# A change to a kernel

A Trainium2 kernel in raw Bass. Each change is traced through the code before it is run; then its result is given, and at the end why.

## The inputs

From the reference program:

~~~python
D_MODEL = 1024
BATCH = 1
SEQ = 512
DEPTH = 2
HEAD_DIM = 64
N_GROUPS = 4
GROUP_WIDTH = D_MODEL // N_GROUPS
D_MIX = N_GROUPS * GROUP_WIDTH
A_Q_HEADS = GROUP_WIDTH // HEAD_DIM
A_KV_HEADS = 2
D_Q_HEADS = GROUP_WIDTH // HEAD_DIM
D_KV_HEADS = 2
B_HEADS = GROUP_WIDTH // HEAD_DIM
C_HEADS = GROUP_WIDTH // HEAD_DIM
CONV_WIDTH = 3
WINDOW = 128
BLOCK = 128
GRID_W = 64
AXIS_DIM = HEAD_DIM // 2
ROPE_THETA = 10000.0
D_FF = 4 * D_MODEL
LN_EPS = 1e-5
RMS_EPS = 1e-6
DN_ALPHA = (2 * DEPTH) ** 0.25
DN_BETA = (8 * DEPTH) ** -0.25
NEG_INF = -1e30
SPLIT_SIZES = (
    A_Q_HEADS * HEAD_DIM, A_KV_HEADS * HEAD_DIM, A_KV_HEADS * HEAD_DIM,
    GROUP_WIDTH, GROUP_WIDTH, GROUP_WIDTH,
    GROUP_WIDTH,
    D_Q_HEADS * HEAD_DIM, D_KV_HEADS * HEAD_DIM, D_KV_HEADS * HEAD_DIM,
)
D_IN_PROJ = 2048
kernel_name = 'hymba_style_hybrid_encoder'
_drawn_inputs = setup_inputs
def setup_inputs(seed: int = 0) -> dict:
    key = jax.random.key(seed)
    ks = jax.random.split(key, 16)
    f32 = jnp.float32
    nrm = lambda k, shape: jax.random.normal(k, shape, dtype=f32)
    return {
        'x': nrm(ks[0], (BATCH, SEQ, D_MODEL)),
        'ln_in_g': 1.0 + 0.02 * nrm(ks[1], (D_MODEL,)),
        'ln_in_b': 0.02 * nrm(ks[2], (D_MODEL,)),
        'w_in': nrm(ks[3], (DEPTH, D_MODEL, D_IN_PROJ)) * D_MODEL ** -0.5,
        'conv_w': nrm(ks[4], (DEPTH, CONV_WIDTH, GROUP_WIDTH)) * CONV_WIDTH ** -0.5,
        'sink': 0.5 * nrm(ks[5], (DEPTH, A_Q_HEADS)),
        'qn_g': 1.0 + 0.02 * nrm(ks[6], (DEPTH, HEAD_DIM)),
        'kn_g': 1.0 + 0.02 * nrm(ks[7], (DEPTH, HEAD_DIM)),
        'grp_g': 1.0 + 0.02 * nrm(ks[8], (DEPTH, D_MIX)),
        'w_out': nrm(ks[9], (DEPTH, D_MIX, D_MODEL)) * (D_MIX ** -0.5) * DN_BETA,
        'ln1_g': 1.0 + 0.02 * nrm(ks[10], (DEPTH, D_MODEL)),
        'ln1_b': 0.02 * nrm(ks[11], (DEPTH, D_MODEL)),
        'w1': nrm(ks[12], (DEPTH, D_MODEL, D_FF)) * (D_MODEL ** -0.5) * DN_BETA,
        'w2': nrm(ks[13], (DEPTH, D_FF, D_MODEL)) * (D_FF ** -0.5) * DN_BETA,
        'ln2_g': 1.0 + 0.02 * nrm(ks[14], (DEPTH, D_MODEL)),
        'ln2_b': 0.02 * nrm(ks[15], (DEPTH, D_MODEL)),
    }
def setup_inputs(seed=0):
    import zlib
    import numpy as np
    out = dict(_drawn_inputs(seed))
    spreads = {}
    factors = {'sink': 8.0, 'qn_g': 8.0, 'kn_g': 8.0, 'grp_g': 5.751}
    for name, (base, spread) in spreads.items():
        noise = np.random.default_rng([zlib.crc32(name.encode()), seed]).standard_normal(out[name].shape)
        drawn = base * np.exp(spread * noise) if base else spread * noise
        out[name] = __import__('jax').numpy.asarray(drawn.astype(out[name].dtype))
    for name, factor in factors.items():
        out[name] = (out[name] * factor).astype(out[name].dtype)
    return out
~~~

## The kernel

This version passes the check below. Parts that the changes do not touch are left out, as marked.

~~~python
import math
from contextlib import ExitStack
import numpy as np
import concourse.bass as bass
from concourse import mybir
F32 = mybir.dt.float32
F32R = mybir.dt.float32r
ALU = mybir.AluOpType
ACT = mybir.ActivationFunctionType
AX_X = mybir.AxisListType.X
P = 128
D_MODEL = 1024
SEQ = 512
DEPTH = 2
HEAD_DIM = 64
GROUP = 256
D_FF = 4 * D_MODEL
# ... lines 18 to 21 left out
LN_EPS = 1e-5
RMS_EPS = 1e-6
ALPHA = (2 * DEPTH) ** 0.25
A_HEADS = 4
TOK = SEQ // P
KT = D_MODEL // P
BANK = 512
# ... lines 29 to 33 left out
IN_BLOCKS = 2 * D_MODEL // (BLOCK // KT)
OUT_BLOCKS = 4
CHUNKS = D_FF // D_MODEL
# ... lines 37 to 57 left out
PER_LAYER = dict(
    w_hi=MLP0 + CHUNKS * CHUNK_OPERANDS, w_lo=MLP0 + CHUNKS * CHUNK_OPERANDS, w_sum=4 * CHUNKS, gained_hi=3, gained_lo=3, w_hi_part=2 * (PARTS - 1), w_lo_part=2 * (PARTS - 1), products=MLP_G0 + CHUNKS * CHUNK_G,
    turned=4 * TOK, h_hi=4 * TOK, h_lo=4 * TOK,
    stats=12, moments=6, row_sum=2, neg_mean=2, row_square=2, var_ready=8, rstd=8, centred=16, normed=16, rows=32,
# ... lines 62 to 69 left out
    added=4 * 8 + CHUNKS * CHUNK_ADDS, relu=32, hidden_square=32, hidden_sum=16 * CHUNKS, hidden_hi=12 * CHUNKS, hidden_lo=12 * CHUNKS,
# ... lines 71 to 107 left out
def build(nc, x_in, w_in, cols_in, rows_in, qk_gain_in, rope_in, dist_in, dft_in, head_dft_in, ident_first_in, out):
    ctx = ExitStack()
    with ctx:
        sems = {}
        def sem(name):
            sems[name] = ctx.enter_context(nc.semaphore(name))
            return sems[name]
# ... lines 115 to 124 left out
        x, _ = place("x", [P, TOK, D_MODEL])
# ... lines 126 to 150 left out
        pT = share("pT", [P, 2, BANK])
        y, at_y = place("y", [P, 2, SEQ])
        at_bz = rest[0] + 4 * (STAGES - 1) * BANK
        bz, _ = place("bz", [P, 2, SEQ], F32, at=at_bz)
        stage = share("stage", [P, STAGES, BANK])
# ... lines 156 to 169 left out
        freq, _ = place("freq", [P, 2, BANK], F32, at=at_sqd)
        head_square, _ = place("head_square", [P, GROUP], F32, at=at_sqd)
        sine, _ = place("sine", [P, 2, SEQ - HALF], F32, at=at_sqd + 4 * 2 * BANK)
        rows, at_rows = place("rows", [P, 2 * D_MODEL])
# ... lines 174 to 187 left out
        moments, _ = place("moments", [P, TOK, 2])
        row_sum, _ = place("row_sum", [P, 2])
        neg_mean, _ = place("neg_mean", [P, 2])
        row_square, _ = place("row_square", [P, 2])
        var_eps, _ = place("var_eps", [P, TOK])
        rstd, _ = place("rstd", [P, TOK])
# ... lines 194 to 200 left out
        sink_e, _ = place("sink_e", [P, 2, 4])
        den, _ = place("den", [P, 2, 4])
        inv, _ = place("inv", [P, 2, 4])
        head_ss, _ = place("head_ss", [P, 2])
        bank = [ctx.enter_context(nc.psum_tensor(f"bank{i}", [P, BANK], F32)) for i in range(8)]
        x_landed = [sem(f"x_landed{t}") for t in range(TOK)]
        x_half_landed = [sem(f"x_half_landed{n}") for n in range(2)]
        w_half_landed = [sem(f"w_half_landed{b}") for b in range(RAW)]
        first_kept = sem("first_kept")
        first_spread = sem("first_spread")
        w_landed = [sem(f"w_landed{s}") for s in range(RAW)]
        third_landed = sem("third_landed")
        ident_landed = sem("ident_landed")
# ... lines 214 to 219 stand in the diff
        def twice(heads):
            return heads.rearrange("p (h d) -> p h d", h=2).unsqueeze(2).to_broadcast([P, 2, 2, HEAD_DIM])
        def at_(l, name, n):
            return l * PER_LAYER[name] + n
        def wait(eng, l, name, n):
            eng.wait_ge(sems[name], at_(l, name, n))
        def turn_bank(which, t, half):
            return bank[2 * t + half if which else 4 + half]
        def first_row(which, half):
            return bank[(2, 6)[which] + half]
        def turned_half(which, t, half):
            place_in_h = (slice(None), slice(4 * half, 4 * half + 4), slice(t * P, (t + 1) * P))
            return turn_bank(which, t, half)[:].rearrange("p (c n) -> p c n", c=4), place_in_h
        def turned_quad(q):
            src = bank[4 + q % 2][:, GROUP:].rearrange("p (c n) -> p c n", c=2)
            g, t = 2 + q // 4, q % 4
            return src, (slice(None), slice(2 * g, 2 * g + 2), slice(t * P, (t + 1) * P))
        def operand(l, c, i):
            return l * PER_LAYER["w_lo"] + c * CHUNK_OPERANDS + (MLP0 + i)
# ... lines 239 to 244 left out
        def _(sp):
            def load_weights(b, half):
                c = slice(half * BLOCK // 2, (half + 1) * BLOCK // 2)
                sp.dma_start(w_raw[:, b, c], w_in[b, :, c]).then_inc((w_half_landed, w_landed)[half][b], 16)
            def load_tile(t):
                sp.dma_start(x[:, t, :], x_in[t]).then_inc(x_landed[t], 16)
            for n in range(2):
                c = slice(n * BANK, (n + 1) * BANK)
                sp.dma_start(x[:, 0, c], x_in[0, :, c]).then_inc(x_half_landed[n], 16)
# ... lines 254 to 260 left out
            sp.dma_start(rope[:], rope_in).then_inc(const_landed, 16)
            sp.dma_start(dist[:], dist_in).then_inc(const_landed, 16)
            sp.dma_start(dft[:], dft_in).then_inc(const_landed, 16)
            sp.dma_start(head_dft[:], head_dft_in).then_inc(const_landed, 16)
            with sp.Fori(0, DEPTH) as l:
                def load(b, s):
                    sp.dma_start(w_raw[:, s, :], w_in[bass.ds(l * BLOCKS + b, 1)].rearrange("a p n -> p (a n)")).then_inc(w_landed[s], 16)
                def load_third(b):
                    sp.dma_start(w_third[:], w_in[bass.ds(l * BLOCKS + b, 1)].rearrange("a p n -> p (a n)")).then_inc(third_landed, 16)
                with sp.If(l > 0):
                    wait(sp, l, "w_lo", 1)
                    sp.dma_start(rope[:], rope_in).then_inc(const_landed, 16)
                    sp.dma_start(dft[:], dft_in).then_inc(const_landed, 16)
                    sp.dma_start(head_dft[:], head_dft_in).then_inc(const_landed, 16)
                    sp.wait_ge(sems["products"], l * PER_LAYER["products"])
                    sp.dma_start(dist[:], dist_in).then_inc(const_landed, 16)
                for b in range(RAW, MLP0 + 2):
                    wait(sp, l, "w_lo", b - 1)
                    load(b, b % RAW)
                for c in range(CHUNKS):
                    b = MLP0 + c * CHUNK_BLOCKS
                    def split_up_to(i):
                        sp.wait_ge(sems["w_lo"], operand(l, c, i + 1))
# ... lines 284 to 294 left out
                    if c == 0:
                        wait(sp, l, "products", MLP_G0 + 2)
                        load_third(b + 6)
                    split_up_to(B22)
                    load_third(b + 7)
                    if c < CHUNKS - 1:
                        split_up_to(T3)
                        load(b + 9, 1)
                        split_up_to(B21)
                        load_third(b + 8)
                        split_up_to(T4)
                        load(b + 10, 0)
                with sp.If(l < DEPTH - 1):
                    sp.wait_ge(sems["w_lo"], operand(l, CHUNKS - 1, T3 + 1))
                    sp.dma_start(w_raw[:, 1, :], w_in[bass.ds((l + 1) * BLOCKS + 1, 1)].rearrange("a p n -> p (a n)")).then_inc(w_landed[1], 16)
                    sp.wait_ge(sems["w_lo"], operand(l, CHUNKS - 1, B21 + 1))
# ... lines 311 to 317 stand in the diff
        @block.tensor
        def _(pe):
            pe.wait_ge(ident_landed, 16)
            pe.wait_ge(const_set, 2)
            def three(dst, s_hi, s_lo, m_hi, m_lo, first, last):
                pe.matmul(dst, s_hi, m_hi, start=first, stop=False)
                pe.matmul(dst, s_hi, m_lo, start=False, stop=False)
                return pe.matmul(dst, s_lo, m_hi, start=False, stop=last)
            def turn_half(l, which, t, half):
                wait(pe, l, "normed", 2 * TOK * which + 2 * t + half + 1)
                for c in range(4):
                    ct = 4 * half + c
                    last = pe.transpose(turn_bank(which, t, half)[:, c * P:(c + 1) * P], x[:, t, ct * P:(ct + 1) * P], ident)
# ... lines 331 to 364 left out
            with pe.Fori(0, DEPTH) as l:
                def first_group(t, kt):
                    c = slice(t * P, (t + 1) * P)
                    return (bank[t][:], h_hi[:, kt, c], h_lo[:, kt, c], *w_cols(kt // 4, kt % 4, BANK, 0, BANK))
# ... lines 369 to 398 left out
                for t in range(TOK):
                    for kt in range(KT):
                        if t == 0 and kt % 4 == 0:
                            block_ready(l, 2 + kt // 4)
                        last = three(bank[4 + t][:], h_hi[:, kt, t * P:(t + 1) * P], h_lo[:, kt, t * P:(t + 1) * P],
                                     *w_cols(2 + kt // 4, kt % 4, BANK, 0, BANK), kt == 0, kt == KT - 1)
# ... lines 405 to 432 left out
                def scores(u):
# ... lines 434 to 442 left out
                    q, k = slice(qb * P, (qb + 1) * P), slice(k0 * P, k1 * P)
# ... lines 444 to 448 left out
                for ct in range(2):
# ... lines 450 to 454 left out
                    for odd in range(2):
                        c = slice(odd * SEQ // 2, (odd + 1) * SEQ // 2)
# ... lines 457 to 463 left out
                def side(k):
# ... lines 465 to 480 left out
                    elif item[0] == "w":
# ... lines 482 to 490 left out
                        for j in range(2):
                            c = 2 * g + j
                            last = three(b[:], mix_hi[:, c, t * P:(t + 1) * P], mix_lo[:, c, t * P:(t + 1) * P],
                                         *w_cols(IN_BLOCKS + g, j, D_MODEL, n * BANK, BANK), j == 0, j == 1)
# ... lines 495 to 564 left out
                def hidden(m, kt, t0, t1, first, last):
                    s_hi, s_lo = w_cols(m // 2, kt, 2 * P, (m % 2) * P, P)
                    c = slice(t0 * P, t1 * P)
# ... lines 568 to 576 left out
                def half_product(a, b, dst, t, kt, first):
                    q = slice(t * P, (t + 1) * P)
                    s_hi, s_lo = hid_hi[:, kt, a, q], hid_lo[:, kt, a, q]
                    m_hi, m_lo = w_cols(SLOT[b], kt, BANK, 0, BANK)
# ... lines 581 to 586 left out
                def halves(c, last_chunk):
                    def added(n):
                        pe.wait_ge(sems["added"], l * PER_LAYER["added"] + c * CHUNK_ADDS + (32 + n))
# ... lines 590 to 603 left out
                    for a, b, dst, first, n in ((S2, T2, 6, False, 1), (S4, B22, 4, False, 3), (A12, B21, 2, True, None),
                                                (S3, T3, 6, False, 5), (A22, T4, 6, False, 11)):
                        operand_ready(c, b)
                        for t in range(2):
                            if n is not None:
                                added(n + t)
                            for kt in range(HALF_KT):
                                if last_chunk and b == T4 and (t, kt) == (0, 3):
                                    with pe.If(l < DEPTH - 1):
# ... lines 613 to 635 left out
                def chunk(c, last_chunk):
                    for m in range(8):
                        if m in (2, 6, 7):
                            pe.wait_ge(sems["added"], l * PER_LAYER["added"] + c * CHUNK_ADDS + (32 - CHUNK_ADDS + {2: 10, 6: 13, 7: 14}[m]))
# ... lines 640 to 645 left out
        def _(act):
            act.dma_start(ident_first[:], ident_first_in).then_inc(ident_landed, 16)
            def split_part(l, b, part, raw=None):
                c = slice(part * PART, (part + 1) * PART)
                done = act.copy(w_hi[:, b % RING, c], (w_raw[:, b % RAW, :] if raw is None else raw)[:, c])
                done.then_inc(sems["w_hi" if part == PARTS - 1 else "w_hi_part"], 1)
            def split(l, b, released=None):
# ... lines 653 to 655 left out
                act.copy(w_hi[:, b % RING, :], w_raw[:, b % RAW, :]).then_inc(sems["w_hi"], 1)
            def split_gained_half(l, b, j, released):
                act.wait_ge(w_landed[b % RAW], l * (16 * LANDED[b % RAW]) + 16 * (b // RAW + 1))
                wait(act, l, "products", released)
                c, g = slice(j * D_MODEL, (j + 1) * D_MODEL), gain_column(b, j)
                act.activation(w_hi[:, b % RING, c], w_raw[:, b % RAW, c], ACT.Copy, scale=cols[:, g:g + 1])\
                   .then_inc(sems["w_hi" if j else "gained_hi"], 1)
            def stream_high(l, which, t, half):
                wait(act, l, "turned", 8 * which + 2 * t + half + 1)
                src, dst = turned_half(which, t, half)
                act.copy(h_hi[dst], src).then_inc(sems["h_hi"], 1)
            def split_in_chunk(l, c, i):
# ... lines 668 to 675 left out
                act.wait_ge(sems["products"], l * PER_LAYER["products"] + c * CHUNK_G + (MLP_G0 + RELEASED[i]))
                act.copy(w_hi[:, SLOT[i], :], raw_of(i)).then_inc(sems["w_hi"], 1)
            def split_of_next_chunk(l, c, i):
# ... lines 679 to 682 left out
                act.wait_ge(sems["products"], l * PER_LAYER["products"] + c * CHUNK_G + (MLP_G0 + NEXT_RELEASED[i]))
                act.copy(w_hi[:, SLOT[i], :], raw_of(CHUNK_OPERANDS + i)).then_inc(sems["w_hi"], 1)
# ... lines 685 to 700 left out
            for half in range(2):
                act.wait_ge(sems["centred"], 2 + half + 1)
                act.copy(rows[:, half * BANK:(half + 1) * BANK], first_row(0, half)[:]).then_inc(first_kept, 1)
            with act.Fori(0, DEPTH) as l:
# ... lines 705 to 709 left out
                for t in range(TOK):
# ... lines 711 to 714 left out
                    act.copy(dv[:, t, :], bank[t][:, QK:BANK]).then_inc(sems["dv_copied"], 1)
                split(l, 4, 4)
                split(l, 5, 4)
                for t in range(TOK):
                    wait(act, l, "products", 4 + t + 1)
                    act.copy(tk[:, t, :], bank[4 + t][:, 0:GROUP + P]).then_inc(sems["tk_copied"], 1)
                    act.copy(ak_twice[:, t, :].rearrange("p (h c d) -> p h c d", h=2, c=2),
                             twice(bank[4 + t][:, GROUP + P:BANK])).then_inc(sems["tk_copied"], 1)
                split(l, 6, 8)
                split(l, 7, 8)
                for j in range(2):
                    wait(act, l, "products", 8 + j + 1)
                    for kv in range(2):
                        own = slice(kv * HEAD_DIM, (kv + 1) * HEAD_DIM)
                        act.activation(aq[own, kv, j, :], bank[j][own, :], ACT.Copy, scale=HEAD_DIM ** -0.5).then_inc(sems["aq_hi"], 1)
                split(l, 8, 10)
                for j in range(2):
                    wait(act, l, "products", 10 + j + 1)
                    act.copy(bz[:, j, :], bank[2 + j][:]).then_inc(sems["bu_copied"], 1)
# ... lines 734 to 739 left out
                def mix_high(g, j, src):
                    c = 2 * g + j
                    act.activation(mix_hi[:, c, :], src, ACT.Copy, scale=cols[:, COL_GRP + c:COL_GRP + c + 1]).then_inc(sems["mix_hi"], 1)
                def exponents(u):
# ... lines 744 to 748 left out
                    if in_d:
                        wait(act, l, "prob_turned", u - STAGES + 1)
                        act.activation(stage[:, u % STAGES, 0:n], bank[u % 2][:, 0:n], ACT.Exp, bias=bias,
                                       scale=HEAD_DIM ** -0.5, accum_out=p_sum[:, quad, i:i + 1]).then_inc(sems["probs"], 1)
# ... lines 753 to 760 left out
                for kv in range(2):
                    wait(act, l, "qk_turned", kv + 1)
                    act.copy(ak_hi[:, kv, :], bank[2 + kv][:]).then_inc(sems["k_hi"], 1)
                wait(act, l, "conv_out", 2)
                square(1, bo[:, 1, :])
                for j in range(2):
                    wait(act, l, "qk_turned", 2 + j + 1)
                    act.copy(dq[:, j, :], bank[j][:]).then_inc(sems["dq_copied"], 1)
                def copy_frequencies(ct):
                    wait(act, l, "freq", ct + 1)
                    wait(act, l, "qk_roped", 2 * TOK)
                    act.copy(freq[:, ct, :], bank[4 + ct][:]).then_inc(sems["freq_copied"], 1)
# ... lines 773 to 779 left out
                for kv in range(2):
                    act.copy(dk_hi[:, kv, :], bank[6 + kv][:]).then_inc(sems["k_hi"], 1)
                exponents(1)
                for ct in range(2):
                    wait(act, l, "mixed", ct + 1)
                    act.copy(sine[:, ct, :], bank[4 + ct][:, HALF:SEQ]).then_inc(sems["sine_copied"], 1)
# ... lines 786 to 791 left out
                def mix_high_quad(q):
                    wait(act, l, "mix_turned", q + 1)
                    src, dst = turned_quad(q)
                    act.copy(mix_hi[dst], src).then_inc(sems["mix_hi"], 1)
                def split_half(b, half, released):
# ... lines 797 to 799 left out
                    c = slice(half * BLOCK // 2, (half + 1) * BLOCK // 2)
                    done = act.copy(w_hi[:, b % RING, c], w_raw[:, b % RAW, c])
                    if half == 1:
                        done.then_inc(sems["w_hi"], 1)
                def copy_turned(u):
# ... lines 805 to 808 left out
                    act.copy(pT[:, u % 2, 0:(k1 - k0) * P], bank[2 + u % 2][:, 0:(k1 - k0) * P]).then_inc(sems["prob_copied"], 1)
# ... lines 810 to 812 left out
                for p in range(PAIRS):
# ... lines 814 to 818 left out
                    if p in (0, 1):
# ... lines 820 to 822 left out
                        act.copy(mix_hi[:, 2 + p, :], co[:, p, :]).then_inc(sems["mix_hi"], 1)
# ... lines 824 to 827 left out
                    if p in (2, 4):
# ... lines 829 to 831 left out
                        act.copy(dq_even[:, j, :], dq[:, j, :]).then_inc(sems["dq_hi"], 1)
                        act.copy(dq_odd[:, j, :], dq[:, j, :]).then_inc(sems["dq_hi"], 1)
# ... lines 834 to 848 left out
                def chunk(c, last):
                    def squared(m):
                        act.wait_ge(sems["products"], l * PER_LAYER["products"] + c * CHUNK_G + (MLP_G0 + m + 1))
# ... lines 852 to 857 left out
                        act.activation(y[:, m % 2, :], bank[m][:], ACT.Relu, scale=ALPHA ** -0.5).then_inc(sems["relu"], 1)
# ... lines 859 to 861 left out
                    def first_quarter(i):
                        act.copy(hid_hi[:, i, A11, :], y[:, 0, 0:HALF_TOK]).then_inc(sems["hidden_hi"], 1)
                    def other_quarters(i):
                        act.copy(hid_hi[:, i, A12:A22 + 1, :], y[:, 1, :].rearrange("p (a n) -> p a n", a=2)).then_inc(sems["hidden_hi"], 1)
                    def sums(i):
                        act.wait_ge(sems["hidden_sum"], l * (16 * CHUNKS) + c * 16 + 4 * (i + 1))
                        act.copy(hid_hi[:, i, S1:S4 + 1, :], hid_sum[:]).then_inc(sems["hidden_hi"], 1)
# ... lines 869 to 889 left out
                def row_moments(t):
                    junk = y[:].rearrange("p a n -> p (a n)")
                    if t == 0:
                        wait(act, l, "hidden_lo", 12 * CHUNKS)
                    else:
                        wait(act, l, "row_square", t)
                    wait(act, l, "added", 32 + CHUNK_ADDS * (CHUNKS - 1) + 8 + t + 1)
                    act.activation(junk, x[:, t, :], ACT.Copy, accum_out=row_sum[:, t:t + 1]).then_inc(sems["row_sum"], 1)
                    wait(act, l, "row_sum", t + 1)
                    act.activation(neg_mean[:, t:t + 1], row_sum[:, t:t + 1], ACT.Copy, scale=-1.0 / D_MODEL).then_inc(sems["neg_mean"], 1)
                    wait(act, l, "neg_mean", t + 1)
                    act.activation(junk, x[:, t, :], ACT.Square, bias=neg_mean[:, t:t + 1], accum_out=row_square[:, t:t + 1])\
                       .then_inc(sems["row_square"], 1)
                def split_parts(b, raw):
# ... lines 904 to 909 stand in the diff
                    split_parts(0, w_third[:])
                row_moments(1)
                with act.If(l < DEPTH - 1):
                    act.wait_ge(w_landed[1], (l + 1) * (16 * LANDED[1]) + 16)
# ... lines 914 to 919 stand in the diff
            dve.memset(half_neg[:], -0.5).then_inc(const_set, 1)
            def split(l, b):
                wait(dve, l, "w_hi", b + 1)
                dve.tensor_tensor(w_lo[:, b % RING, :], w_raw[:, b % RAW, :], w_hi[:, b % RING, :].bitcast(F32),
                                  ALU.subtract).then_inc(sems["w_lo"], 1)
            def split_gained_half(l, b, j):
                if j:
                    wait(dve, l, "w_hi", b + 1)
                else:
                    wait(dve, l, "gained_hi", b - 9 + 1)
                c, g = slice(j * D_MODEL, (j + 1) * D_MODEL), gain_column(b, j)
                dve.scalar_tensor_tensor(out=w_lo[:, b % RING, c], in0=w_raw[:, b % RAW, c], scalar=cols[:, g:g + 1],
                                         in1=w_hi[:, b % RING, c].bitcast(F32), op0=ALU.mult, op1=ALU.subtract)\
# ... lines 933 to 953 left out
            def split_part(l, b, part):
# ... lines 955 to 959 left out
                c = slice(part * PART, (part + 1) * PART)
                raw = w_third[:] if b == 0 else w_raw[:, 1, :]
                dve.tensor_tensor(w_lo[:, b % RING, c], raw[:, c], w_hi[:, b % RING, c].bitcast(F32),
                                  ALU.subtract).then_inc(sems["w_lo" if last else "w_lo_part"], 1)
            def row_stats(t, n):
                dve.bn_stats(bn[:, t, n, :], x[:, t, n * BANK:(n + 1) * BANK]).then_inc(sems["stats"], 1)
            def variance(t, stats_done, moments_done, eps=LN_EPS / ALPHA ** 2):
                counted = dve.to_reg(stats_done)
                dve.wait_ge(x_landed[t] if t else x_half_landed[1], 16)
                dve.wait_ge(sems["stats"], counted)
                dve.bn_aggr(moments[:, t, :], bn[:, t, :, :].rearrange("p a b -> p (a b)")).then_inc(sems["moments"], 1)
                dve.wait_ge(sems["moments"], moments_done)
                dve.tensor_scalar(var_eps[:, t:t + 1], moments[:, t, 1:2], eps, None, ALU.add).then_inc(sems["var_ready"], 1)
            def variance_of_squares(l, t):
# ... lines 974 to 990 stand in the diff
                for half in range(2):
                    dve.wait_ge(sems["centred"], 8 * k + (2 * t + half + 1))
                    c = slice(half * BANK, (half + 1) * BANK)
                    dve.scalar_tensor_tensor(out=x[:, t, c], in0=x[:, t, c], scalar=rstd[:, t:t + 1],
                                             in1=rows[:, D_MODEL + half * BANK:D_MODEL + (half + 1) * BANK],
                                             op0=ALU.mult, op1=ALU.add).then_inc(sems["normed"], 1)
            def first_of_layer(l, t):
                return l * 6 + (4 + t + 1)
            def normalise_first(l, t):
                centre(2 * l + 1, t, first_of_layer(l, t))
                scale(2 * l + 1, t)
            def low_half(l, which, t, half):
# ... lines 1003 to 1008 left out
            def input_stats(t):
# ... lines 1010 to 1012 left out
                variance(t, 2 * t + 2, t + 1, LN_EPS)
            def first_norm(t):
                def row(which, half):
# ... lines 1016 to 1019 left out
                    return rows[:, half * BANK:(half + 1) * BANK]
                halves = [slice(half * BANK, (half + 1) * BANK) for half in range(2)]
                dve.wait_ge(sems["moments"], t + 1)
                for half, c in enumerate(halves):
                    dve.scalar_tensor_tensor(out=x[:, t, c], in0=x[:, t, c], scalar=moments[:, t, 0:1], in1=row(0, half),
                                             op0=ALU.subtract, op1=ALU.mult).then_inc(sems["centred"], 1)
                dve.wait_ge(sems["rstd"], t + 1)
                for half, c in enumerate(halves):
                    dve.wait_ge(sems["centred"], 2 * t + half + 1)
                    dve.scalar_tensor_tensor(out=x[:, t, c], in0=x[:, t, c], scalar=rstd[:, t:t + 1], in1=row(1, half),
                                             op0=ALU.mult, op1=ALU.add).then_inc(sems["normed"], 1)
# ... lines 1031 to 1033 left out
            variance(0, 2, 1, LN_EPS)
# ... lines 1035 to 1044 left out
            with dve.Fori(0, DEPTH) as l:
# ... lines 1046 to 1049 left out
                for t in range(TOK):
# ... lines 1051 to 1054 left out
                    dve.tensor_reduce(qk_ss[:, t, :], sqd[:, t % 2, :].rearrange("p (h d) -> p h d", h=QK_HEADS), AX_X, ALU.add)\
                       .then_inc(sems["qk_sum"], 1)
                    wait(dve, l, "qk_sum", t + 1)
                    dve.tensor_scalar(qk_ss[:, t, :], qk_ss[:, t, :], 1.0 / HEAD_DIM, RMS_EPS, ALU.mult, ALU.add)\
# ... lines 1059 to 1067 left out
                for t in range(TOK):
# ... lines 1069 to 1085 left out
                    dve.tensor_tensor(qkr[:, t, 0:GROUP], rope_a[:, 0:GROUP], rope_b[:, 0:GROUP], ALU.add).then_inc(sems["qk_roped"], 1)
                    dve.tensor_tensor(dk_twice[:, t, :].rearrange("p (h c d) -> p h c d", h=2, c=2),
                                      twice(rope_a[:, GROUP:QK]), twice(rope_b[:, GROUP:QK]), ALU.add).then_inc(sems["qk_roped"], 1)
                split(l, 6)
                split(l, 7)
                for j in range(2):
                    for kv in range(2):
                        own, other = slice(kv * HEAD_DIM, (kv + 1) * HEAD_DIM), slice((1 - kv) * HEAD_DIM, (2 - kv) * HEAD_DIM)
# ... lines 1094 to 1101 left out
                for odd, op in enumerate((ALU.add, ALU.subtract)):
                    dve.tensor_tensor(folded[:, 2 * odd:2 * odd + 2, :], tk[:, 0:2, 0:GROUP], tk[:, 2:4, 0:GROUP], op)\
                       .then_inc(sems["folded"], 1)
                for j in range(2):
# ... lines 1106 to 1113 left out
                    dve.scalar_tensor_tensor(out=o[:, 1:SEQ], in0=z[:, 0:SEQ - 1], scalar=tap[0], in1=o[:, 1:SEQ],
                                             op0=ALU.mult, op1=ALU.add).then_inc(sems["conv_step"], 1)
                    wait(dve, l, "conv_step", 4 * j + 3)
                    dve.scalar_tensor_tensor(out=o[:, 0:SEQ - 1], in0=z[:, 1:SEQ], scalar=tap[2], in1=o[:, 0:SEQ - 1],
                                             op0=ALU.mult, op1=ALU.add).then_inc(sems["conv_step"], 1)
# ... lines 1119 to 1133 left out
                def mean_square(dst, src, done):
                    dve.tensor_scalar(dst, src, ALPHA ** 2 / GROUP, ALPHA ** 2 * RMS_EPS, ALU.mult, ALU.add).then_inc(sems["square_mean"], 1)
                def scale_quad(q):
# ... lines 1137 to 1139 left out
                    if q < 4:
                        dve.tensor_tensor(den[:, b, :], p_sum[:, b, :], sink_e[:, b, :], ALU.add).then_inc(sems["denom"], 1)
# ... lines 1142 to 1160 left out
                def row_maximum(u):
                    in_d, j, kv, qb, k0, k1 = unit(u)
                    n = (k1 - k0) * P
                    sl = slice(u % 2, u % 2 + 1)
# ... lines 1165 to 1167 left out
                    if not in_d:
# ... lines 1169 to 1172 left out
                        dve.scalar_tensor_tensor(out=stage[:, u % STAGES, 0:n], in0=dist[:, d0:d0 + n], scalar=2.0 ** (-8.0 * (head + 1) / A_HEADS),
                                                 in1=bank[u % 2][:, 0:n], op0=ALU.mult, op1=ALU.add).then_inc(sems["biased"], 1)
# ... lines 1175 to 1187 left out
                def side(k):
# ... lines 1189 to 1194 left out
                    elif item[0] == "w":
# ... lines 1196 to 1201 left out
                        xs = x[:, t, n * BANK:(n + 1) * BANK]
                        dve.scalar_tensor_tensor(out=xs, in0=b[:], scalar=group_r[:, g, t:t + 1], in1=xs, op0=ALU.mult, op1=ALU.add)\
                           .then_inc(sems["added"], 1)
                        if g == 3:
                            wait(dve, l, "added", adds_before(k) + 1)
                            row_stats(t, n)
                            if n == 1:
                                variance(t, l * 12 + (8 + 2 * t + 2), first_of_layer(l, t))
# ... lines 1210 to 1214 left out
                for ct in range(2):
# ... lines 1216 to 1218 left out
                    dve.tensor_tensor(o[:, SEQ - 1:HALF - 1:-1], cosine[:, 1:HALF - 1], sine[:, ct, :], ALU.add).then_inc(sems["fourier_step"], 1)
# ... lines 1220 to 1255 left out
                def chunk(c, last):
# ... lines 1257 to 1264 left out
                    def other_quarters(i):
# ... lines 1266 to 1273 left out
                        sum_(S1, a21, quarter[A22], ALU.add, None)
# ... lines 1275 to 1278 left out
                        dve.tensor_tensor(hid_lo[:, i, A12:A22 + 1, :], y[:, 1, :].rearrange("p (a n) -> p a n", a=2),
                                          hid_hi[:, i, A12:A22 + 1, :].bitcast(F32), ALU.subtract).then_inc(sems["hidden_lo"], 1)
                        hidden_high(3 * i + 3)
                        dve.tensor_tensor(hid_lo[:, i, S1:S4 + 1, :], hid_sum[:], hid_hi[:, i, S1:S4 + 1, :].bitcast(F32),
                                          ALU.subtract).then_inc(sems["hidden_lo"], 1)
                    def add(n):
                        p, t = n // 2, n % 2
                        ready, dst, half, tile, before = ((1, 6, 0, 0, None), (3, 4, 1, 2, None), (5, 6, 1, 0, None), (7, 4, 1, 0, 4),
                                                          (9, 2, 0, 0, 0), (11, 6, 1, 2, 2), (13, 6, 0, 2, None))[p]
                        dve.wait_ge(sems["products"], l * PER_LAYER["products"] + c * CHUNK_G + (MLP_G0 + 8 + ready + t))
                        dve.wait_ge(sems["added"], l * PER_LAYER["added"] + c * CHUNK_ADDS + (32 if before is None else 32 + before + t + 1))
                        xs = x[:, tile + t, half * BANK:(half + 1) * BANK]
                        dve.tensor_tensor(xs, bank[dst + t][:], xs, ALU.add).then_inc(sems["added"], 1)
# ... lines 1292 to 1299 stand in the diff
                    low(W2)
                    first_quarter(0)
                    other_quarters(0)
                    low(W3)
                    first_quarter(1)
                    low(B11)
                    other_quarters(1)
                    sum_weights(l, c, T1)
                    first_quarter(2)
                    low(T1)
                    other_quarters(2)
                    sum_weights(l, c, T2)
                    first_quarter(3)
# ... lines 1313 to 1315 left out
                    add(0)
                    low(B22)
                    add(1)
                    add(2)
                    add(3)
# ... lines 1321 to 1323 left out
                    add(4)
                    add(5)
                    low(T4)
                    add(6)
                    add(7)
                    add(8)
                    add(9)
                    if not last:
                        add(10)
                        low(CHUNK_OPERANDS + W0)
                        add(11)
                        low(CHUNK_OPERANDS + W1)
                        add(12)
# ... lines 1337 to 1373 stand in the diff
        @block.gpsimd
        def _(pool):
            def load_params(l):
                pool.dma_start(cols[:], cols_in[bass.ds(l, 1)].rearrange("a p n -> p (a n)")).then_inc(sems["param"], 16)
                pool.dma_start(qk_gain[:], qk_gain_in[bass.ds(l, 1)].to_broadcast([P, QK])).then_inc(sems["param"], 16)
            def load_rows(k):
                pool.wait_ge(sems["normed"], 8 * k)
                pool.dma_start(rows[:], rows_in[bass.ds(k - 1, 1)].to_broadcast([P, 2 * D_MODEL])).then_inc(sems["rows"], 16)
            def power(dst, src, n):
                return pool.tensor_tensor(dst, src, half_neg[:, 0:n], ALU.pow)
            def layer_norm_rstd(k, t0=0, t1=TOK):
                for t in range(t0, t1):
                    pool.wait_ge(sems["var_ready"], 4 * k + (t + 1))
                    power(rstd[:, t:t + 1], var_eps[:, t:t + 1], 1).then_inc(sems["rstd"], 1)
# ... lines 1388 to 1391 left out
            def split_low_part(l, b, part):
# ... lines 1393 to 1397 left out
                c = slice(part * PART, (part + 1) * PART)
# ... lines 1399 to 1401 left out
            layer_norm_rstd(0, 0, 1)
            for part in range(2):
                split_low_part(0, 0, part)
            layer_norm_rstd(0, 1, 2)
# ... lines 1406 to 1409 left out
            layer_norm_rstd(0, 2, 3)
# ... lines 1411 to 1413 left out
            layer_norm_rstd(0, 3)
            with pool.Fori(0, DEPTH) as l:
# ... lines 1416 to 1418 left out
                for g in range(2):
                    wait(pool, l, "group_square", 2 * g + 2)
                    pool.tensor_tensor(sqg[:, 0, :], sqg[:, 0, :], sqg[:, 1, :], ALU.add).then_inc(sems["square_added"], 1)
# ... lines 1422 to 1428 left out
                for q in range(8):
                    g, t = q // 4, q % 4
                    if q >= 5:
                        layer_norm_rstd(2 * l + 1, q - 5, q - 4)
# ... lines 1433 to 1437 left out
                    wait(pool, l, "square_mean", 2 + q + 1)
                    power(group_r[:, 2 + g, t:t + 1], mean_sq[:, 2 + g, t:t + 1], 1).then_inc(sems["group_rstd"], 1)
                    if q == 0:
                        pool.dma_start(dq_even[HEAD_DIM:P, :, :], dq_lo[0:HEAD_DIM, :, :]).then_inc(sems["dq_moved"], 16)
                        pool.dma_start(dq_odd[0:HEAD_DIM, :, :], dq_lo[HEAD_DIM:P, :, :]).then_inc(sems["dq_moved"], 16)
                    if q == 2:
                        wait(pool, l, "w_lo", 12)
                        split_low(l, 12)
                    if q == 3:
                        load_rows(2 * l + 1)
                    if q == 4:
                        split_low(l, 13)
                layer_norm_rstd(2 * l + 1, TOK - 1)
# ... lines 1451 to 1457 stand in the diff
        w_out=w_out, ln1_g=ln1_g, ln1_b=ln1_b, w1=w1, w2=w2, ln2_g=ln2_g, ln2_b=ln2_b).items()}
    lane = np.arange(HEAD_DIM)
    heads = np.concatenate([head_of(j, kv) * HEAD_DIM + lane for j in range(2) for kv in range(2)])
    order = dict(a_q=0, a_k=256, a_v=384, b_u=512, b_gate=768, c_gate=1024, c_u=1280, d_q=1536, d_k=1792, d_v=1920)
    def columns(name, n, perm=None):
        return order[name] + (np.arange(n) if perm is None else perm)
    def tiles(w, n_rows, width):
        return w.reshape(n_rows, P, width).transpose(1, 0, 2).reshape(P, n_rows * width)
    weights = np.zeros((DEPTH * BLOCKS + RAW, P, BLOCK), np.float32)
    cols = np.empty((DEPTH + 1, P, N_COLS), np.float32)
    for l in range(DEPTH + 1):
        m = min(l, DEPTH - 1)
        grp = a["grp_g"][m].reshape(4, GROUP)
# ... lines 1471 to 1474 left out
    for l in range(DEPTH):
# ... lines 1476 to 1479 left out
        for i, c in enumerate(token_major):
            for j in range(2):
                blocks[2 * i + j] = tiles(w[j * 512:(j + 1) * 512, c], 4, BANK)
# ... lines 1483 to 1485 left out
        wo = a["w_out"][l].reshape(4, GROUP, D_MODEL)
        for i, g in enumerate([wo[1], wo[2], wo[0][heads], wo[3][heads]]):
            blocks[IN_BLOCKS + i] = tiles(g, 2, D_MODEL)
        for c in range(CHUNKS):
# ... lines 1490 to 1493 left out
            w2 = a["w2"][l][c * 1024:(c + 1) * 1024].reshape(HALF_KT, 2, P, 2, BANK)
            for i, (k, n) in enumerate(((0, 0), (0, 1), (1, 1), (1, 0))):
                blocks[first + 4 + i] = w2[:, k, :, n, :].transpose(1, 0, 2).reshape(P, BLOCK)
    rows = np.stack([np.concatenate([a[f"{n}_g"][l], a[f"{n}_b"][l]]) for l in range(DEPTH) for n in ("ln1", "ln2")])
    first = np.concatenate([a["ln_in_g"].reshape(KT, P).T, a["ln_in_b"].reshape(KT, P).T], axis=1)
    qk_gain = np.stack([np.concatenate([np.tile(a["qn_g"][l], 4), np.tile(a["kn_g"][l], 2)])
                        for l in list(range(DEPTH)) + [DEPTH - 1]])
# ... lines 1501 to 1517 left out
    for h in range(2):
        sl = slice(h * HEAD_DIM, (h + 1) * HEAD_DIM)
        head_dft[sl, 0, sl] = np.cos(turn) / np.sqrt(HEAD_DIM)
        head_dft[sl, 1, sl] = np.sin(turn) / np.sqrt(HEAD_DIM)
    return dict(x=a["x"].reshape(TOK, P, D_MODEL), weights=weights, cols=cols, rows=rows,
                qk_gain=qk_gain, rope=np.ascontiguousarray(rope), dist=dist, dft=np.ascontiguousarray(dft),
                head_dft=head_dft.astype(f32), ident_first=np.concatenate([np.eye(P, dtype=f32), first], axis=1))
def kernel(**inputs):
# ... lines 1526 to 1532 left out
    out = nc.dram_tensor("out_h", (TOK, P, D_MODEL), F32, kind="ExternalOutput").ap()
    build(nc, *args, out)
    result = run_bass_kernel_spmd(nc, [arrays], core_ids=[0])
    return result.results[0]["out_h"].reshape(1, SEQ, D_MODEL)
~~~

## The check

Each version is built for the chip and then run in the instruction-level simulator with its race detector on. The run must end, and the outputs must be finite and agree with the reference within bounds. A version can fail by a data race, a semaphore race, a deadlock, NaN or inf, wrong values, a read of memory that it has not written, or a refusal by the build. The simulator fills memory that was never written with NaN and refuses most reads of bytes that still belong to an earlier tile.

## Change 1, to the kernel above

~~~diff
--- before.py
+++ after.py
@@ -214,6 +214,9 @@
         const_landed = sem("const_landed")
         sem("table")
         const_set = sem("const_set")
+        gain_spread = sem("gain_spread")
+        last_scaled = sem("last_scaled")
+        last_normed = sem("last_normed")
         for name in PER_LAYER:
             sem(name)
         out_written = sem("out_written")
@@ -311,7 +314,10 @@
                     sp.dma_start(w_third[:], w_in[bass.ds((l + 1) * BLOCKS, 1)].rearrange("a p n -> p (a n)")).then_inc(third_landed, 16)
             for t in range(TOK):
                 for half in range(2):
-                    sp.wait_ge(sems["normed"], DEPTH * PER_LAYER["normed"] + 2 * t + half + 1)
+                    if t < TOK - 1:
+                        sp.wait_ge(last_normed, 2 * t + half + 1)
+                    else:
+                        sp.wait_ge(sems["normed"], (2 * DEPTH) * (2 * TOK) + half + 1)
                     c = slice(half * BANK, (half + 1) * BANK)
                     sp.dma_start(out[t, :, c], x[:, t, c]).then_inc(out_written, 16)
             sp.wait_ge(out_written, 2 * 16 * TOK)
@@ -904,6 +910,10 @@
                     wait(act, l + 1, "products", NEXT_RELEASED[b] - CHUNK_G)
                     for part in range(PARTS):
                         split_part(l + 1, b, part, raw)
+                with act.If(l > DEPTH - 2):
+                    act.wait_ge(sems["rows"], 16 * 2 * DEPTH)
+                    for half in range(2):
+                        act.copy(bank[half][:], rows[:, half * BANK:(half + 1) * BANK]).then_inc(gain_spread, 1)
                 row_moments(0)
                 with act.If(l < DEPTH - 1):
                     act.wait_ge(third_landed, (l + 1) * (48 * CHUNKS))
@@ -914,6 +924,12 @@
                     split_parts(1, w_raw[:, 1, :])
                     stream_high(l + 1, 0, 0, 0)
                     stream_high(l + 1, 0, 0, 1)
+            for t in range(TOK - 1):
+                act.wait_ge(sems["rstd"], 4 * 2 * DEPTH + t + 1)
+                for half in range(2):
+                    act.wait_ge(sems["centred"], 8 * 2 * DEPTH + 2 * t + half + 1)
+                    c = slice(half * BANK, (half + 1) * BANK)
+                    act.activation(x[:, t, c], x[:, t, c], ACT.Copy, scale=rstd[:, t:t + 1]).then_inc(last_scaled, 1)
         @block.vector
         def _(dve):
             dve.memset(ones[:], 1.0).then_inc(const_set, 1)
@@ -974,17 +990,21 @@
                 wait(dve, l, "row_square", t + 1)
                 dve.tensor_scalar(var_eps[:, t:t + 1], row_square[:, t:t + 1], 1.0 / D_MODEL, LN_EPS / ALPHA ** 2, ALU.mult, ALU.add)\
                    .then_inc(sems["var_ready"], 1)
-            def centre(k, t, moments_done=None):
+            def centre(k, t, moments_done=None, in_banks=False):
                 if moments_done is not None:
                     dve.wait_ge(sems["moments"], moments_done)
                 dve.wait_ge(sems["rows"], 16 * k)
                 for half in range(2):
                     c = slice(half * BANK, (half + 1) * BANK)
+                    row = rows[:, c]
+                    if in_banks:
+                        dve.wait_ge(gain_spread, half + 1)
+                        row = bank[half][:]
                     if moments_done is None:
-                        dve.scalar_tensor_tensor(out=x[:, t, c], in0=x[:, t, c], scalar=neg_mean[:, t:t + 1], in1=rows[:, c],
+                        dve.scalar_tensor_tensor(out=x[:, t, c], in0=x[:, t, c], scalar=neg_mean[:, t:t + 1], in1=row,
                                                  op0=ALU.add, op1=ALU.mult).then_inc(sems["centred"], 1)
                     else:
-                        dve.scalar_tensor_tensor(out=x[:, t, c], in0=x[:, t, c], scalar=moments[:, t, 0:1], in1=rows[:, c],
+                        dve.scalar_tensor_tensor(out=x[:, t, c], in0=x[:, t, c], scalar=moments[:, t, 0:1], in1=row,
                                                  op0=ALU.subtract, op1=ALU.mult).then_inc(sems["centred"], 1)
             def scale(k, t):
                 dve.wait_ge(sems["rstd"], 4 * k + (t + 1))
@@ -1292,8 +1312,8 @@
                     def stats_of(tile, half, after):
                         wait(dve, l, "added", 32 + CHUNK_ADDS * (CHUNKS - 1) + after + 1)
                         row_stats(tile, half)
-                    def variance_of_stats(t):
-                        variance(t, l * 12 + (16 + 2 * (t - 2) + 2), l * 6 + (8 + t - 1))
+                    def variance_of_stats(t, n_stats):
+                        variance(t, l * 12 + (16 + n_stats), l * 6 + (8 + t - 1))
                     def low(*operands):
                         for i in operands:
                             split_in_chunk(l, c, i)
@@ -1337,37 +1357,52 @@
                         add(13)
                         return
                     k = 2 * l + 2
-                    variance_of_squares(l, 0)
-                    centre(k, 0)
-                    scale(k, 0)
-                    add(10)
-                    stats_of(2, 1, 10)
-                    variance_of_squares(l, 1)
-                    centre(k, 1)
-                    add(11)
-                    scale(k, 1)
                     with dve.If(l < DEPTH - 1):
+                        variance_of_squares(l, 0)
+                        centre(k, 0)
+                        scale(k, 0)
+                        add(10)
+                        stats_of(2, 1, 10)
+                        variance_of_squares(l, 1)
+                        centre(k, 1)
+                        add(11)
+                        scale(k, 1)
                         stream_low(l + 1, 0, 0)
-                    add(12)
-                    stats_of(2, 0, 12)
-                    variance_of_stats(2)
-                    with dve.If(l < DEPTH - 1):
+                        add(12)
+                        stats_of(2, 0, 12)
+                        variance_of_stats(2, 2)
                         for part in range(PARTS):
                             split_part(l + 1, 0, part)
                         stream_low(l + 1, 0, 1)
-                    centre(k, 2, l * 6 + (8 + 1))
-                    with dve.If(l < DEPTH - 1):
+                        centre(k, 2, l * 6 + (8 + 1))
                         for part in range(PARTS):
                             split_part(l + 1, 1, part)
-                    stats_of(3, 1, 11)
-                    scale(k, 2)
-                    add(13)
-                    stats_of(3, 0, 13)
-                    variance_of_stats(3)
-                    centre(k, 3, l * 6 + (8 + 2))
-                    with dve.If(l < DEPTH - 1):
+                        scale(k, 2)
+                        stats_of(3, 1, 11)
+                        add(13)
+                        stats_of(3, 0, 13)
+                        variance_of_stats(3, 4)
                         stream_low(l + 1, 0, 2)
-                    scale(k, 3)
+                        centre(k, 3, l * 6 + (8 + 2))
+                        scale(k, 3)
+                    with dve.If(l > DEPTH - 2):
+                        variance_of_squares(l, 0)
+                        centre(k, 0, None, True)
+                        add(10)
+                        stats_of(2, 1, 10)
+                        variance_of_squares(l, 1)
+                        centre(k, 1, None, True)
+                        add(11)
+                        stats_of(3, 1, 11)
+                        add(12)
+                        stats_of(2, 0, 12)
+                        variance_of_stats(2, 3)
+                        centre(k, 2, l * 6 + (8 + 1), True)
+                        add(13)
+                        stats_of(3, 0, 13)
+                        variance_of_stats(3, 4)
+                        centre(k, 3, l * 6 + (8 + 2), True)
+                        scale(k, 3)
                 with dve.Fori(0, CHUNKS - 1) as c:
                     chunk(c, False)
                 chunk(CHUNKS - 1, True)
@@ -1451,7 +1486,24 @@
                 load_params(l + 1)
                 wait(pool, l, "hidden_lo", 12 * CHUNKS)
                 load_rows(2 * l + 2)
-                layer_norm_rstd(2 * l + 2)
+                with pool.If(l < DEPTH - 1):
+                    layer_norm_rstd(2 * l + 2)
+            pool.wait_ge(sems["rows"], 16 * 2 * DEPTH)
+            def add_offset(t, half):
+                pool.wait_ge(last_scaled, 2 * t + half + 1)
+                c = slice(half * BANK, (half + 1) * BANK)
+                pool.tensor_tensor(x[:, t, c], x[:, t, c], rows[:, D_MODEL + half * BANK:D_MODEL + (half + 1) * BANK],
+                                   ALU.add).then_inc(last_normed, 1)
+            layer_norm_rstd(2 * DEPTH, 0, 1)
+            add_offset(0, 0)
+            add_offset(0, 1)
+            layer_norm_rstd(2 * DEPTH, 1, 2)
+            add_offset(1, 0)
+            add_offset(1, 1)
+            layer_norm_rstd(2 * DEPTH, 2, 3)
+            add_offset(2, 0)
+            layer_norm_rstd(2 * DEPTH, 3)
+            add_offset(2, 1)
 def lay_out(x, ln_in_g, ln_in_b, w_in, conv_w, sink, qn_g, kn_g, grp_g, w_out, ln1_g, ln1_b, w1, w2, ln2_g, ln2_b):
     a = {k: np.asarray(v) for k, v in dict(
         x=x, ln_in_g=ln_in_g, ln_in_b=ln_in_b, w_in=w_in, conv_w=conv_w, sink=sink, qn_g=qn_g, kn_g=kn_g, grp_g=grp_g,
~~~

### Trace

1. Hunks in order.
   - Three semaphores are added: `gain_spread`, `last_scaled`, `last_normed`.
   - SP output waits: tiles 0 to 2 use `last_normed`, tile 3 uses `normed`.
   - ACT, last layer: copies `rows[:, 0:1024]` into `bank[0]` and `bank[1]`.
   - ACT, after the loop: scales `x` tiles 0 to 2 in place by `rstd`.
   - DVE `centre`: optional gain operand from the banks. `variance_of_stats` takes a stats count.
   - DVE last chunk: split into a branch for l=0 and a branch for l=1.
   - Pool: the second norm's `rstd` runs in the loop only for l=0. After the loop it does the last `rstd` values and six offset adds.

2. Are banks 0 and 1 free when ACT writes them? In the last chunk, `hidden` uses `bank[m]` for m=0..7. The adds read `dst + t` with dst in 6, 4, 2, so banks 2 to 7. Their `ready` values 1, 3, 5, 7, 9, 11, 13 cover seven two-tile products, all with those destinations. PE's chunk start waits on `added` at m=2, 6 and 7, not at 0 or 1, which fits. ACT itself waited for `MLP_G0 + m + 1` in `squared(m)`, so PE's last writes to banks 0 and 1 are complete. PE's next-layer work stands under `pe.If(l < DEPTH - 1)` and is skipped at l=1. A DVE read of a hidden bank in an omitted line would precede its `hidden_lo`. Pool waits `hidden_lo` at `12 * CHUNKS` before `load_rows(4)`, and ACT waits for that load. The banks are free.

3. Is the row value the right one? `load_rows(k)` adds 16 for k=1..4, giving 64. ACT waits `16 * 2 * DEPTH` = 64, so it reads ln2 of layer 1. The load waits `normed` >= 32, which is 8 initial, 16 from layer 0 and 8 from layer 1's first norm. No later load overwrites `rows`. ACT's fp32 write to PSUM is legal. DVE then has one PSUM input, `in1`, with `in0` and the scalar in SBUF, which is legal.

4. Could ACT's copy collide with DVE? `centre` waits `gain_spread` >= 1 before bank 0 and >= 2 before bank 1. While ACT writes bank 1, DVE may read bank 0. The Trainium skill's PSUM page places collisions within one bank and quadrant; these are different banks. Only two increments ever occur, at l=1.

5. Can ACT's new wait form a cycle? Its chunk work is finished. Row load 4 needs `hidden_lo` and `normed` 32, neither of which needs `row_moments`. `row_moments(0)` already waited on the full `hidden_lo`. Then `row_square` releases `variance_of_squares`, and DVE continues. No cycle.

6. DVE l=0 branch. The old order was centre 2, splits of block 1, stats (3,1), scale 2, add 13, ..., centre 3, stream_low 2, scale 3. The new one puts scale 2 before stats (3,1), and stream_low 2 before centre 3. Scale 2 needs `rstd` 8+3=11. Pool computes it from `var_ready` 11, emitted already, and its If is taken at l=0. Does moving stream_low 2 starve something? The printed waits on these `centred` counts belong to DVE's scale, so moving it ahead of centre 3 withholds nothing another engine needs. Scale 3 followed it before as well. `normed` still rises in the order tile 0, 1, 2, 3.

7. Stats counts. For l=0: (2,1) gives 17, (2,0) gives 18, variance 2 waits 16+2. Then (3,1) gives 19, (3,0) gives 20, variance 3 waits 16+4. For l=1 the base is 28: (2,1) 29, (3,1) 30, (2,0) 31, and variance 2 waits 12+16+3=31. (3,0) gives 32, and variance 3 waits 32. Was 31 needed? Yes, a wait at 30 would miss (2,0), and the argument 3 covers it. Moments: tile 2 is 6+9=15, tile 3 is 16, and `centre` asks for `l * 6 + 9` and `l * 6 + 10`.

8. Adds in the l=1 branch. Add 10 writes tile 2 half 1, 11 tile 3 half 1, 12 tile 2 half 0, 13 tile 3 half 0. Stats follow with after=10, 11, 12, 13, each waiting for exactly that add. PE's A22·T4 products wait for added 11 and 12, supplied by adds 10 and 11 before add 12 waits on the product. There is no circular wait. Tiles 0 and 1 receive no later add, since adds 10 to 13 touch tiles 2 and 3 only, so centring them first is sound.

9. Tail counts on ACT. `rstd` before the last norm is 4+8+4=16, and ACT waits 17, 18, 19. `centred` before it is 32; ACT waits 33..38, the exact halves of tiles 0 to 2. The scale operand `rstd[:, t:t+1]` is written by Pool before its increment. In-place `x` accesses follow DVE's centring. ACT's own earlier reads of tiles 0 and 1 finished before `row_square`, which DVE waited on.

10. Tail on Pool. It waits for rows, then `var_ready` 17, writes `rstd` 0, and adds after `last_scaled` 1 and 2. Tile 1 uses 3 and 4. After `rstd` 2 comes half (2,0) at 5; then Pool waits `var_ready` 20 before (2,1) at 6. Could the late (2,1) block DVE? DVE never waits on `last_scaled` or `last_normed`; it reaches variance 3 by itself. ACT's half (2,1) needs `rstd` 19 and `centred` 38 only. Pool's operands are all SBUF, with offset columns 1024 and up disjoint from nothing being written. Reads of `x` come from ACT, across a semaphore, so no Pool core depends on another core's unfinished write.

11. DVE tile 3: scale waits `rstd` 20 and `centred` 39 and 40, then raises `normed` to 33 and 34. SP waits 32+half+1, the same values. For tiles 0 to 2 `last_normed` 1..6 arrives from Pool in the same half order as SP waits. Removing `normed` increments for tiles 0 to 2 at l=1 leaves no printed later wait short: `load_rows(4)` needed 32 and there is no load 5.

12. Values: (x-mean)·gain, then ·rstd, then +offset, as before. A `Copy` activation with a column scale applies the same factor. `var_eps` and `rstd` columns of the previous norm are consumed before overwrite, as DVE's `normed` of tile t at k=3 precedes its `var_ready` at k=4. The extra If bodies bring more register expressions; `l > DEPTH - 2` has the form of the existing `l > 0`. Nothing printed shows a limit reached.

13. Weighing: no fault follows from the printed lines. The riskiest new access is ACT's write to banks 0 and 1 while PE still finishes the last products. It is closed by the `squared(m)` product waits, by `act.wait_ge(sems["rows"], 16 * 2 * DEPTH)`, and by the adds' destinations 2 to 7. Some doubt stays with omitted lines and the builder's registers. The forecast is a pass.

Verdict before the run: it passes the check (chance of passing: 87 in 100).

### Result

The version passed the check. It also gave the right result on a Trainium2 chip.

## Why change 1 passed

A near version failed with a data race:

~~~text
RaceCondition: Single-core race (core 0)
READ(bn_100) without proper synchronization with prior op WRITE(bn_100) which is DVE instruction #1078, but this READ is only synchronized with DVE instructions through #1077.
Prior Instruction I-6691 : DVE BNStats wait:S[added]>=R[DVE_tmp_6688] out=[dt.float32@bn_100_set+24:[[48, 128], [1, 6]]] in=[dt.float32@x_49_set+2048:[[4096, 128], [1, 512]]]  update:S[stats]++1
Current Instruction I-6696 : DVE BNStatsAggregate wait:S[stats]>=R[DVE_tmp_6692] out=[dt.float32@moments_101_set+4:[[8, 128], [1, 2]]] in=[dt.float32@bn_100_set+24:[[48, 128], [1, 12]]]  update:S[moments]++1
~~~

From that version to this one:

~~~diff
--- before.py
+++ after.py
@@ -1313,6 +1313,6 @@
                         wait(dve, l, "added", 32 + CHUNK_ADDS * (CHUNKS - 1) + after + 1)
                         row_stats(tile, half)
-                    def variance_of_stats(t):
-                        variance(t, l * 12 + (16 + 2 * (t - 2) + 2), l * 6 + (8 + t - 1))
+                    def variance_of_stats(t, n_stats):
+                        variance(t, l * 12 + (16 + n_stats), l * 6 + (8 + t - 1))
                     def low(*operands):
                         for i in operands:
@@ -1371,5 +1371,5 @@
                         add(12)
                         stats_of(2, 0, 12)
-                        variance_of_stats(2)
+                        variance_of_stats(2, 2)
                         for part in range(PARTS):
                             split_part(l + 1, 0, part)
@@ -1382,5 +1382,5 @@
                         add(13)
                         stats_of(3, 0, 13)
-                        variance_of_stats(3)
+                        variance_of_stats(3, 4)
                         stream_low(l + 1, 0, 2)
                         centre(k, 3, l * 6 + (8 + 2))
@@ -1397,9 +1397,9 @@
                         add(12)
                         stats_of(2, 0, 12)
-                        variance_of_stats(2)
+                        variance_of_stats(2, 3)
                         centre(k, 2, l * 6 + (8 + 1), True)
                         add(13)
                         stats_of(3, 0, 13)
-                        variance_of_stats(3)
+                        variance_of_stats(3, 4)
                         centre(k, 3, l * 6 + (8 + 2), True)
                         scale(k, 3)
~~~

The easiest place to break is the `l > DEPTH - 2` branch. It moves `stats_of(3, 1, 11)` ahead of tile 2's second statistics, on the shared counter `stats`.

At l=1 the counter stands at 12 + 16 = 28. Tile 2 half 1 makes 29, tile 3 half 1 makes 30, and tile 2 half 0 makes 31. `variance_of_stats(2, 3)` waits for 12 + (16 + 3) = 31, so `bn_aggr` follows both halves it reads.

The near version called `variance_of_stats(2)`, which waited for 12 + (16 + 2) = 30, a count already met by tile 3's half. Its message fits. The unordered write is to `bn_100_set+24`, tile 2 half 0 (2 × 12), from `x_49_set+2048`. The aggregate reads 12 elements there into `moments_101_set+4` and is covered only through #1077, with the write at #1078.

In the kernel before the change the old formula was safe by order: both tile 2 statistics came before `stats_of(3, 1, 11)`.

The rule comes from the message and the Trainium skill's VectorE page: DVE program order does not make a read after a write safe, so a wait or an explicit drain must cover the write. What the near version does on the chip was not run.

The trace in hindsight. The forecast was right. Step 7 decided it: it counted 29, 30, 31 and said a wait at 30 would miss tile 2 half 0, which is exactly the near version's race. Step 2 partly guessed about unprinted DVE reads of the hidden banks, and step 6 judged the earlier `stream_low(l + 1, 0, 2)` from printed waits only. The simulator pass settles step 13's doubts about left-out lines there and about the builder's registers. The chip run shows only that its result was right.

To carry over. When a change moves one tile's increment ahead of another's on a shared cumulative semaphore, recount each wait by position in the new order. The target must include the last write that the reader uses, even when writer and reader are both on DVE.
